# A change to a kernel

A Trainium2 kernel in raw Bass. Each change is traced through the code before it is run; then its result is given, and at the end why.

## The inputs

From the reference program:

~~~python
D_MODEL = 1024
BATCH = 1
SEQ = 256
DEPTH = 2
D_MIX = D_MODEL
SB_HEAD_DIM = 64
SB_HEADS = (D_MIX // 2) // SB_HEAD_DIM
SB_WIDTH = SB_HEADS * SB_HEAD_DIM
SB_BLOCK = 128
GLA_HEADS = 4
GLA_DV = (D_MIX // 2) // GLA_HEADS
GLA_DK = GLA_DV // 2
GLA_K_WIDTH = GLA_HEADS * GLA_DK
GLA_V_WIDTH = GLA_HEADS * GLA_DV
GLA_RANK = 16
GLA_GATE_NORM = 16.0
GLA_CHUNK = 64
D_IN_PROJ = 3 * SB_WIDTH + 2 * GLA_K_WIDTH + 2 * GLA_V_WIDTH + GLA_RANK
N_GROUPS = 4
EXPERTS_PER_GROUP = 8
TOP_K_IN_GROUP = 2
D_EXPERT = 256
N_MOD = 6
EPS = 1e-6
GRID_W = 64
ROPE_THETA = 10000.0
NEG_INF = -1e30
Q_BLOCK = 128
MLA_HEADS = 4
MLA_Q_RANK = 192
MLA_KV_RANK = 128
MLA_NOPE_DIM = 64
MLA_ROPE_DIM = 32
MLA_V_DIM = 64
DIFF_HEADS = 4
DIFF_QK_DIM = 32
DIFF_V_DIM = 64
SWA_Q_HEADS = 4
SWA_KV_HEADS = 2
SWA_GROUP = SWA_Q_HEADS // SWA_KV_HEADS
SWA_HEAD_DIM = 64
WINDOW = 128
SWA_BLOCK = 128
NA_HEADS = 4
NA_HEAD_DIM = 64
NA_ROWS_MAX = 8
NA_COLS = 16
D_FF = 4 * D_MODEL
def setup_inputs(seed=0):
    out = dict(first_inputs(seed))
    for name, value in second_inputs(seed + 1).items():
        if name != "x":
            out[name + "_2"] = value
    return out
def setup_inputs(seed=0):
    import zlib
    import numpy as np
    out = dict(_drawn_inputs(seed))
    spreads = {}
    factors = {'norm_mix': 2.989,
     'b_gk': 2.969,
     'q_gain': 8.0,
     'k_gain': 5.098,
     'gla_gain': 5.491,
     'b_router_grp': 24.198,
     'b_router_exp': 17.467,
     'mla_q_norm_g_2': 13.916,
     'diff_lambda_k1_2': 2.923,
     'diff_lambda_q2_2': 4.029,
     'diff_lambda_k2_2': 8.0,
     'diff_subln_g_2': 8.728,
     'swa_sinks_2': 8.0,
     'norm_ffn': 5.751,
     'mla_kv_norm_g_2': 3.412,
     'na_rpb_2': 4.207,
     'out_g_mla_2': 6.679,
     'out_g_swa_2': 5.666,
     'out_g_na_2': 6.193,
     'norm2_g_2': 3.384}
    for name, (base, spread) in spreads.items():
        noise = np.random.default_rng([zlib.crc32(name.encode()), seed]).standard_normal(out[name].shape)
        drawn = base * np.exp(spread * noise) if base else spread * noise
        out[name] = __import__('jax').numpy.asarray(drawn.astype(out[name].dtype))
    for name, factor in factors.items():
        out[name] = (out[name] * factor).astype(out[name].dtype)
    return out
~~~

## The kernel

This version passes the check below. Parts that the changes do not touch are left out, as marked.

~~~python
import math
from contextlib import ExitStack
import numpy as np
import concourse.bass as bass
from concourse import mybir
F32 = mybir.dt.float32
F32R = mybir.dt.float32r
U32 = mybir.dt.uint32
ALU = mybir.AluOpType
ACT = mybir.ActivationFunctionType
AX = mybir.AxisListType
EPS = 1e-6
NEG = -1e30
RING = 4
SPLIT = 3
CH = 2048
ORDER = {"mix1": "2201210121101234012341234211234123412341234123412341234123412341234",
         "mix2": "0132301201230123021301230130212301230121031302323021310013022213101301232023012302031213"}
def layout(parts):
    at, n = {}, 0
    for name, w in parts:
        at[name] = (n, w)
        n += w
    return at, n
CONSTS = [("ident", 128), ("tri", 128), ("neg1", 128), ("mneg", 128), ("keep", 128), ("glam", 128),
          ("swa", 512), ("nam", 64), ("cos32", 32), ("sin32", 32), ("cos64", 64), ("sin64", 64),
          ("reset", 256), ("iota8", 8), ("ones", 128), ("stri", 128), ("slot", 128)]
PARAMS = [("c", 8)]
# ... lines 29 to 34 left out
C_AT, C_N = layout(CONSTS)
P_AT, P_N = layout(PARAMS)
class Eng:
    def __init__(self, sem):
        self.sem, self.n, self.items = sem, 0, []
    def op(self, fn, *waits, inc=True, chain=True):
        w = [t for t in waits if t is not None]
        if chain and self.n:
            w.append((self.sem, self.n))
        if inc:
            self.n += 1
        self.items.append((w, fn, self.sem if inc else None, 1))
        return (self.sem, self.n)
    def dma(self, fn, sem, value, *waits):
        self.items.append(([t for t in waits if t is not None], fn, sem, 16))
        return (sem, value)
    def begin(self, sem):
        self.outer = (self.items, self.n, self.sem)
        self.items, self.n, self.sem = [], 0, sem
    def end(self, flag, wait, at=None):
        body = self.items
        self.items, self.n, self.sem = self.outer
        item = ("if", flag, wait, body)
        if at is None:
            self.items.append(item)
        else:
            self.items[at] = item
    def now(self):
        return (self.sem, self.n) if self.n else None
    def replay(self, eng, items=None):
        seen = {}
        for waits, fn, sem, by in self.items if items is None else items:
            if waits == "if":
                flag, wait, body = fn, sem, by
                eng.wait_ge(*wait)
                seen[wait[0]] = max(seen.get(wait[0], 0), wait[1])
                with eng.If(eng.value_load(flag, min_val=0, max_val=1) > 0):
                    self.replay(eng, body)
# ... lines 73 to 83 left out
def program(nc, a, out, plan):
    ctx = ExitStack()
    with ctx:
        base = (nc.sbuf_base + 63) // 64 * 64
        top = [base]
        ctx.enter_context(nc.sbuf_tensor("fence", [128, (nc.sbuf_usable_end - base) // 4 - 32], F32))
        def sb(name, shape, dt=F32, at=None):
            if at is None:
                at = top[0]
                top[0] += (int(np.prod(shape[1:])) * 4 + 31) // 32 * 32
                assert top[0] <= nc.sbuf_usable_end
            return nc.alloc_sbuf_tensor_at(name, shape, dt, offset=at)
        def sem(name):
            return ctx.enter_context(nc.semaphore(name))
# ... lines 98 to 103 left out
        sw = sb("sw", [128, SPLIT * 2 * CH], at=top[0] - SPLIT * 2 * CH * 4)
# ... lines 105 to 115 left out
        U_N = 9216
        A_N = (nc.sbuf_usable_end - top[0]) // 128 * 32
# ... lines 118 to 120 left out
        ps = ctx.enter_context(nc.psum_tensor("ps", [128, 8, 512], F32))
        PE, DV, AC, PO, SP = (Eng(sem(f"e_{n}")) for n in ("pe", "dve", "act", "pool", "sp"))
        ENG = (PE, DV, AC, PO)
        def C(name):
            o, w = C_AT[name]
            return cst[:, o:o + w]
        def PR(name, rows=128):
            o, w = P_AT[name]
            return prm[0:rows, o:o + w]
        ident = C("ident")
        def carve(off, *dims, of=ar):
            n = int(np.prod(dims))
            assert off + n <= of.shape[1], (off, n, of.shape)
            v = of[:, off:off + n]
            if len(dims) == 2:
                return v.rearrange("p (a b) -> p a b", b=dims[1])
            if len(dims) == 3:
                return v.rearrange("p (a b c) -> p a b c", b=dims[1], c=dims[2])
            if len(dims) == 4:
                return v.rearrange("p (a b c d) -> p a b c d", b=dims[1], c=dims[2], d=dims[3])
            return v
        def bc(ap, axis, n):
            v = ap.unsqueeze(axis)
            shape = list(v.shape)
            shape[axis] = n
            return v.to_broadcast(shape)
        def V(name, *args, w=(), **kw):
            return DV.op(lambda e: getter(e, name)(*args, **kw), *w)
        table = {}
        def getter(e, name):
            return table[name](e)
        table.update({
            "copy": lambda e: e.tensor_copy, "tt": lambda e: e.tensor_tensor, "ts": lambda e: e.tensor_scalar,
# ... lines 154 to 157 left out
        def G(name, *args, w=(), **kw):
            return PO.op(lambda e: getter(e, name)(*args, **kw), *w)
        def A(out_, in_, func, w=(), **kw):
            return AC.op(lambda e: e.activation(out_, in_, func, **kw), *w)
        def acopy(out_, in_, w=()):
            return AC.op(lambda e: e.activation(out_, in_, ACT.Copy), *w)
        def mm(out_, pairs, w=()):
            t, n = None, len(pairs)
            for i, (l, r) in enumerate(pairs):
                t = PE.op(lambda e, l=l, r=r, i=i: e.matmul(out_, l, r, start=(i == 0), stop=(i == n - 1)),
                          *(w if i == 0 else ()), inc=(i == n - 1), chain=False)
            return t
        def mm1(out_, l, r, start, stop, w=(), inc=False):
            return PE.op(lambda e: e.matmul(out_, l, r, start=start, stop=stop, skip_group_check=True), *w,
                         inc=inc, chain=False)
        def parts3(l, r):
            return [(l[0], r[0]), (l[0], r[1]), (l[1], r[0])]
        def tr(out_, in_, w=(), inc=True):
            k = in_.shape[0]
            return PE.op(lambda e: e.transpose(out_, in_, ident[0:k, 0:k]), *w, inc=inc, chain=False)
        class Banks:
            def __init__(self, lo=0, hi=8):
                self.lo, self.hi, self.at, self.freed = lo, hi, lo, [[] for _ in range(8)]
            def get(self, n=1):
                if self.at + n > self.hi:
                    self.at = self.lo
                b = self.at
                self.at += n
                w = [t for i in range(b, b + n) for t in self.freed[i]]
                for i in range(b, b + n):
                    self.freed[i] = None
                return b, w
            def put(self, b, n, *tokens):
                for i in range(b, b + n):
                    self.freed[i] = [t for t in tokens if t is not None]
        pb = Banks()
        class Stream:
            def __init__(self):
                self.sems = [sem(f"w{i}") for i in range(RING)]
                self.plan, self.raw_free, self.toks, self.tiles = [], [], [], []
                self.at = self.ready = 0
                self.hold = True
                self.spl_free, self.n_spl, self.spl_of = [()] * SPLIT, 0, {}
            def add(self, src, *dims, parts=128, split=True):
                n, slot = len(self.plan), len(self.plan) % RING
                size = int(np.prod(dims))
                tile = ring[0:parts, slot, 0:size]
                self.plan.append((tile, dims, split, parts, size))
                self.raw_free.append(None)
                v = tile.rearrange("p (a b) -> p a b", b=dims[1]) if len(dims) == 2 else tile
                waits = [lambda: self.raw_free[n - RING]] if n >= RING else []
                self.toks.append(SP.dma(lambda e: e.dma_start(v, src), self.sems[slot], 16 * (n // RING + 1), *waits))
            def prepare(self):
                while self.ready < len(self.plan) and self.ready < self.at + SPLIT:
                    n = self.ready
                    tile, dims, split, parts, size = self.plan[n]
                    def shaped(v):
                        return v.rearrange("p (a b) -> p a b", b=dims[1]) if len(dims) == 2 else v
                    if split:
                        if self.hold:
                            return
                        s = self.n_spl % SPLIT
                        if self.spl_free[s] is None:
                            return
                        self.n_spl += 1
                        self.spl_of[n] = s
                        hi, lo = spl[0:parts, s, 0, 0:size], spl[0:parts, s, 1, 0:size]
                        t = AC.op(lambda e, hi=hi, tile=tile: e.activation(hi, tile, ACT.Copy), self.toks[n], *self.spl_free[s], chain=False)
                        t = DV.op(lambda e, hi=hi, lo=lo, tile=tile: e.tensor_tensor(lo, tile, hi, ALU.subtract), t, chain=False)
                        self.spl_free[s] = None
                        self.raw_free[n] = t
                        self.tiles.append(((shaped(hi), shaped(lo)), t))
                    else:
                        self.tiles.append((shaped(tile), self.toks[n]))
                    self.ready += 1
            def release(self):
                self.hold = False
                self.prepare()
            def next(self):
                n = self.at
                self.at += 1
                self.prepare()
                return (*self.tiles[n], n)
            def free(self, n, tok):
                if n in self.spl_of:
                    self.spl_free[self.spl_of[n]] = (tok,)
                else:
                    self.raw_free[n] = tok
                self.prepare()
        W = Stream()
        def barrier():
            toks = [e.now() for e in ENG]
            for e in ENG:
                e.items.append(([t for t in toks if t is not None], None, None, 0))
            pb.freed = [[] for _ in range(8)]
            pb.at = 0
        def merge(gens, order=""):
            live = dict(enumerate(gens))
            def step(q):
                try:
                    next(live[q])
                except StopIteration:
                    del live[q]
# ... lines 261 to 266 left out
        def lanes(order, *gens):
            toks = [PE.now(), AC.now(), DV.now(), PO.now()]
            for e in ENG:
                e.items.append((toks, None, None, 0))
            W.hold = True
            merge(gens, order)
            barrier()
            W.release()
        s_ld = sem("s_ld")
        n_ld = 0
        def load(dst, src, *waits):
            nonlocal n_ld
            n_ld += 16
            SP.dma(lambda e: e.dma_start(dst, src), s_ld, n_ld, *waits)
# ... lines 281 to 283 left out
        LD = (s_ld, n_ld)
# ... lines 285 to 288 left out
        def rstd(dst, ss, dim, w=()):
            n = dst.shape[-1]
            G("ts", dst, ss, 1.0 / dim, EPS, ALU.mult, ALU.add, w=w)
            return G("tt", dst, dst, mh[:, 0:n], ALU.pow)
        sq_tok = {}
        def square(i, c, t):
            h = slice(c * 512, c * 512 + 512)
            sq_tok[i, c] = A(xn[:, i, h], x[:, i, h], ACT.Square, accum_out=st[:, 4 + 2 * i + c:5 + 2 * i + c], w=[t])
        def row_rstd(i):
            G("tt", st[:, i:i + 1], st[:, 4 + 2 * i:5 + 2 * i], st[:, 5 + 2 * i:6 + 2 * i], ALU.add, w=[sq_tok[i, 0], sq_tok[i, 1]])
            return rstd(st[:, 2 + i:3 + i], st[:, i:i + 1], 1024)
        def norm():
            t = [row_rstd(i) for i in range(2)]
            for i in range(2):
                tn = V("ts", xn[:, i, :], x[:, i, :], st[:, 2 + i:3 + i], None, ALU.mult, w=[t[i]])
            return tn
        def norm_T(stage, gain, shift=None, w=()):
            t = [row_rstd(i) for i in range(2)]
            t = [V("ts", dg[:, i, :], ident, st[:, 2 + i:3 + i], None, ALU.mult, w=[t[i]]) for i in range(2)]
            th = to_T(x, stage, gain, shift, w, diag=t)
            W.release()
            return th
        def split2(hi, lo, src, w):
            t = acopy(hi, src, w=w)
            return V("tt", lo, src, hi, ALU.subtract, w=[t])
        def to_T(src, stage, gain, shift, w, split=True, diag=None):
            toks, each = [], []
            for k2 in range(4):
# ... lines 317 to 336 left out
            return toks if split else each
        def rows(wap, c0, cn, k0, kn):
            return wap[:, c0:c0 + cn].rearrange("(p k) n -> p k n", k=8)[:, k0:k0 + kn, :]
        def cols(cn, w, sink, last=False):
            b, bw = pb.get(2)
            done = [None] * 2
            for half in range(2):
                tile, tok, n = W.next()
                for i in range(2):
                    for k in range(4):
                        kk = 4 * half + k
                        pr = parts3([v[:, kk, i * 128:(i + 1) * 128] for v in hT], [v[:, k, :] for v in tile])
                        for q, (l, r) in enumerate(pr):
                            t = mm1(ps[:, b + i, 0:cn], l, r, kk == 0 and q == 0, kk == 7 and q == 2,
                                    w=[tok, w[kk // 2], *bw], inc=(k == 3 and q == 2))
                    done[i] = t
                if half:
                    used = [sink(i, ps[:, b + i, 0:cn], done[i]) for i in range(2)]
                W.hold = W.hold or (last and half == 1)
                W.free(n, t)
            pb.put(b, 2, *used)
            return used
# ... lines 359 to 378 left out
        CACT = V("tt", cact[:, 16:24], cact[:, 8:16], cc, ALU.mult)
        V("memset", ccol[:, :, :], 0.0)
        CACT = V("copy", ccol[:, :, 0:1], cact[:, 16:24].unsqueeze(2))
        s_gb = sem("s_gb")
        def ada_plan(l, blocks):
            for c in blocks:
                for half in range(2):
                    W.add(rows(a["w_ada"][l], c * 512, 512, 4 * half, 4), 4, 512, split=False)
        def gate_bias(l):
            w = DV.now()
            for g, s in ((0, 2), (1, 5)):
                t = AC.dma(lambda e, g=g, s=s: e.dma_start(
                    gate[:, g, :], a["b_ada"][l, s * 1024:(s + 1) * 1024].partition_broadcast(128)),
                    s_gb, 32 * l + 16 * g + 16, w)
            return (s_gb, 32 * l + 32)
# ... lines 394 to 423 left out
        def residual(c, i, p, t, g=None):
            xs = x[:, i, c * 512:(c + 1) * 512]
            if g is None:
                t1 = V("tt", xs, xs, p, ALU.add, w=[t])
                square(i, c, t1)
                return t1
            tmp = xn[:, i, c * 512:(c + 1) * 512]
            t1 = V("tt", tmp, p, gate[:, g, c * 512:(c + 1) * 512], ALU.mult, w=[t])
            square(i, c, V("tt", xs, xs, tmp, ALU.add))
            return t1
        def cols_plan(wap, c0, cn):
            for half in range(2):
                W.add(rows(wap, c0, cn, 4 * half, 4), 4, cn)
        def out_proj(mix, stage, gain, w, g=None):
            tt = to_T(mix, stage, gain, None, w)
            for c in range(2):
                cols(512, tt, lambda i, p, t, c=c: residual(c, i, p, t, g), c == 1)
        def mix1_plan(l):
            win = a["w_in"][l]
            if l == 0:
                ada_plan(0, range(4))
            W.add(rows(win, 3072, 16, 0, 8), 8, 16, split=False)
            for c in (0, 512, 1536, 1024, 2048, 2560):
                cols_plan(win, c, 512)
            ada_plan(l, range(4, 12))
            if l == 0:
                ada_plan(1, range(4))
            for c in range(2):
                cols_plan(a["w_out"][l], c * 512, 512)
# ... lines 453 to 464 left out
            def sink(c):
                return lambda i, p, t: (acopy if i else lambda o, s, w: V("copy", o, s, w=w))(
                    proj[:, i, c * 512:(c + 1) * 512], p, w=[t])
# ... lines 468 to 541 left out
                    def scores(j):
                        pr, ct = slice(64 * j, 64 * j + 64), g
                        kk, qq = qkT[pr, 4 + ct, :], qkT[pr, ct, :]
                        return ((ps[:, b + j, 0:256], kk[:, 0:128], qq), (ps[:, b + j, 256:384], kk[:, 128:256], qq[:, 128:256]))
# ... lines 546 to 662 left out
            def chained(gens):
                for g in gens:
                    yield from g
# ... lines 666 to 670 left out
        def moe_plan(l):
            wg, wu, wd = (a[k][l].rearrange("g e a b -> (g e) a b") for k in ("w_gate", "w_up", "w_down"))
            for e in range(33):
                if e < 32:
                    W.add(wg[e].rearrange("(p k) f -> p k f", k=8), 8, 256)
                    W.add(wu[e].rearrange("(p k) f -> p k f", k=8), 8, 256)
                if e:
                    W.add(wd[e - 1].rearrange("(p k) d -> p k d", k=2), 2, 1024)
            over_at.append(len(SP.items))
            SP.items.append(None)
        def overflow(l, totals, w):
            v = carve(U_N + 3568, 16)
            V("ts", v[:, 0:4], totals, 128.5, None, ALU.is_gt, w=w)
            V("tt", v[:, 4:8], v[:, 0:4], C("iota8")[:, 0:4], ALU.mult)
            V("red", v[:, 8:10], v[:, 0:8].rearrange("p (a b) -> p a b", b=4), AX.X, ALU.add)
            return V("copy", flags[:, l, :], v[:, 8:10])
# ... lines 687 to 718 left out
                def source(eng, q, e):
                    if not group:
                        group.append(eng.value_load(flags[0:1, l, 1:2], min_val=0, max_val=3))
                    v = wv[q][bass.ds(group[0], 1), e, :, :].rearrange("o a b -> (o a) b")
                    return v.rearrange("(p k) f -> p (k f)", p=128)
# ... lines 724 to 753 left out
        def moe(l):
            barrier()
            S = U_N
            stage = carve(S, 8, 256)
            P = carve(S + 2048, 2, 512)
# ... lines 759 to 787 left out
            def top(v):
                for i in range(2):
                    V("max", m8[:, i, :], v[:, i, :])
                    V("maxidx", ixt[:, i, :], m8[:, i, :], v[:, i, :])
                return V("copy", et8, ixt[:, :, :])
# ... lines 793 to 805 left out
            def places(v):
                return V("tt", v.rearrange("p i (g s) -> p (i g) s", s=128), bc(C("slot"), 1, 8),
                         bc(pos.rearrange("p i g -> p (i g)"), 2, 128), ALU.is_equal)
# ... lines 809 to 879 left out
            def turn(e):
                q = e % 2
                for f in range(2):
                    t = tr(ps[:, 4 + q, 128 * f:128 * f + 128], hs[q][:, f::2], w=[h_done[q], aT_done[q]])
                tr_done[q] = t
                src = ps[:, 4 + q, 0:256].rearrange("p (f n) -> p f n", f=2)
                t = AC.op(lambda eng: eng.activation(aT[q][0], src, ACT.Copy), t, aT_free[q], chain=False)
                aT_done[q] = DV.op(lambda eng: eng.tensor_tensor(aT[q][1], src, aT[q][0], ALU.subtract), t, chain=False)
            def back(g, t, i):
                for c in range(2):
                    for z in range(2):
                        tm = mm1(ps[:, 6 + c, :], pT[:, g, 128 * i:128 * i + 128], ys[z][:, 512 * c:512 * c + 512],
                                 z == 0, z == 1, w=[t, *tpT, sc_free[c]], inc=(z == 1))
                    o = xn[:, i, 512 * c:512 * c + 512]
                    if g == 0:
                        sc_free[c] = V("copy", o, ps[:, 6 + c, :], w=[tm])
                    else:
                        sc_free[c] = V("tt", o, o, ps[:, 6 + c, :], ALU.add, w=[tm])
                return tm
            pending = []
            for e in range(33):
# ... lines 901 to 933 left out
                if e and d % 8 == 7:
                    yv = ps[:, 0:2, :].rearrange("p c n -> p (c n)")
                    t = acopy(ys[0], yv, w=[td, ys_free])
                    t = y_free = V("tt", ys[1], yv, ys[0], ALU.subtract, w=[t])
                    pending = [(d // 8, t, i) for i in range(2)]
                W.hold = e == 32
                if n is not None:
                    W.free(n, td)
            for p in pending:
                back(*p)
            rest(l, flag[0], pos, ew)
            gv = gate[:, 1, :]
            for i in range(2):
                for c in range(2):
                    h = slice(512 * c, 512 * c + 512)
                    V("tt", xn[:, i, h], xn[:, i, h], gv[:, h], ALU.mult)
                    square(i, c, V("tt", x[:, i, h], x[:, i, h], xn[:, i, h], ALU.add))
            barrier()
        s_na = sem("s_na")
        n_na = [0]
        def mix2_plan(l):
            for c in range(5):
                cols_plan(a["w_in_2"][l], c * 480, 480)
            W.add(a["mla_w_uq_2"][l][0:128, :], 384, split=False)
            W.add(a["mla_w_uq_2"][l][128:192, :], 384, parts=64, split=False)
            W.add(a["mla_w_uk_2"][l], 256, split=False)
            W.add(a["mla_w_uv_2"][l], 256, split=False)
            for c in range(2):
                cols_plan(a["w_out_2"][l], c * 512, 512)
        def mix2(l):
            barrier()
            proj = carve(0, 2, 2400)
            q3 = carve(4800, 2, 1152)
            naT = carve(7104, 4, 6, 64)
            mix = carve(8640, 2, 1024)
            stage = carve(10688, 8, 256)
            rp = a["na_rpb"][l]
            toks = None
            for s in range(2):
                for h in range(4):
                    src = bass.AP(rp.tensor, rp.offset + 76 + 31 * s + 465 * h, [[1, 64], [31, 6], [1, 64]])
                    n_na[0] += 16
                    toks = AC.dma(lambda e, s=s, h=h, src=src: e.dma_start(naT[64 * s:64 * s + 64, h, :, :], src),
                                  s_na, n_na[0])
            th = norm_T(stage, PR(f"n1{l}"))
            class Lane:
                def __init__(self, n, qk, pt, ptT, tmp):
                    self.bk, self.sm = Banks(2 * n, 2 * n + 2), st[:, 160 + 56 * n:216 + 56 * n]
                    (self.qT, self.kT), self.pt, self.ptT, self.tmp = qk, pt, ptT, tmp
            def hd(ap, d):
                return ap.rearrange("p i (h d) -> p i h d", d=d)
            def na_bias(i, hh):
                v = naT[:, 2 - 2 * hh:4 - 2 * hh, :, :].rearrange("p h r c -> p h (r c)")
                return v[:, ::-1, 128 * i:128 * i + 256][:, :, ::-1]
            def rope(L, dst, src, heads, dim, E=V, w=()):
                hf = dim // 2
                cs, sn = (bc(C(f"{n}{dim}").rearrange("p (i d) -> p i d", i=2), 2, heads) for n in ("cos", "sin"))
                x1, x2 = src[:, :, :, 0:hf], src[:, :, :, hf:dim]
                r1, r2, r3, r4 = (L.tmp(q, heads * hf).rearrange("p i (h d) -> p i h d", d=hf) for q in range(4))
                E("tt", r1, x1, cs, ALU.mult, w=w)
                E("tt", r2, x2, sn, ALU.mult)
                E("tt", r3, x2, cs, ALU.mult)
                E("tt", r4, x1, sn, ALU.mult)
                yield
                E("tt", dst[:, :, :, 0:hf], r1, r2, ALU.subtract)
                L.t = E("tt", dst[:, :, :, hf:dim], r3, r4, ALU.add)
                yield
            LL = Lane(0, (carve(0, 4, 256, of=sw), carve(1024, 4, 256, of=sw)), carve(2048, 4, 256, of=sw),
                      carve(3072, 4, 2, 128, of=sw), lambda q, n: carve(10752 + 128 * q, 2, n, of=sw))
            LD_ = Lane(1, (carve(0, 2, 256, of=hw), carve(512, 2, 256, of=hw)), carve(1024, 4, 256, of=hw),
                       carve(2048, 2, 2, 128, of=hw), lambda q, n: carve(15296 + 512 * q, 2, n))
            LW = Lane(2, (carve(11456, 4, 256), carve(12480, 2, 256)), carve(12992, 4, 256), carve(14016, 4, 2, 128),
                      lambda q, n: carve(12992 + 384 * q, 2, n))
            xc, rq = xn[:, :, 512:864], carve(10688, 2, 384)
            kv = q3[:, :, 640:1024].rearrange("p i (h d) -> p i h d", d=96)
            lam_i = 0.8 - 0.6 * math.exp(-0.3 * l)
            for h in range(4):
                G("tt", naT[:, h, :, :], naT[:, h, :, :], bc(C("nam")[:, ::-1], 1, 6), ALU.add, w=[toks])
            for c in range(5):
                def sink(i, p, t, c=c):
                    o = proj[:, i, c * 480:(c + 1) * 480]
                    return acopy(o, p, w=[t]) if i else V("copy", o, p, w=[t])
                u = cols(480, th, sink)
                if c == 0:
                    sq, sm = carve(4800, 2, 320), LL.sm
                    V("tt", sq, proj[:, :, 0:320], proj[:, :, 0:320], ALU.mult, w=u)
                    V("red", sm[:, 24:26], sq[:, :, 0:192], AX.X, ALU.add)
                    t = V("red", sm[:, 26:28], sq[:, :, 192:320], AX.X, ALU.add)
                    rstd(sm[:, 28:30], sm[:, 24:26], 192, w=[t])
                    t_n = rstd(sm[:, 30:32], sm[:, 26:28], 128)
                    for _ in rope(LW, hd(xc[:, :, 320:352], 32), hd(proj[:, :, 320:352], 32), 1, 32, E=G, w=[*u, th[-1]]):
                        pass
                    t_pe = LW.t
                    sm, lv, tl = LD_.sm, PR(f"lam{l}"), carve(15168, 64)
                    V("tt", tl[:, 0:32], lv[:, 0:32], lv[:, 32:64], ALU.mult)
                    V("tt", tl[:, 32:64], lv[:, 64:96], lv[:, 96:128], ALU.mult)
                    t = V("red", sm[:, 32:34], tl.rearrange("p (a b) -> p a b", b=32), AX.X, ALU.add)
                    t_l = A(sm[:, 34:36], sm[:, 32:34], ACT.Exp, w=[t])
                elif c == 1:
                    for _ in rope(LD_, hd(xn[:, :, 0:512], 32), hd(proj[:, :, 352:864], 32), 16, 32, E=G, w=u):
                        pass
                    sm = LL.sm
                    V("tt", xc[:, :, 0:192], proj[:, :, 0:192], bc(sm[:, 28:30], 2, 192), ALU.mult, w=[t_n])
                    V("tt", xc[:, :, 192:320], proj[:, :, 192:320], bc(sm[:, 30:32], 2, 128), ALU.mult)
                    for i in range(2):
                        V("copy", kv[:, i, :, 64:96], bc(xc[:, i, 320:352], 1, 4), w=[t_pe])
                    sm = LD_.sm
                    V("tt", sm[:, 36:37], sm[:, 35:36], sm[:, 34:35], ALU.subtract, w=[t_l])
                    V("ts", sm[:, 37:38], sm[:, 36:37], -lam_i, None, ALU.add)
                elif c == 3:
                    for _ in rope(LW, hd(rq, 64), hd(proj[:, :, 1120:1504], 64), 6, 64, E=G, w=u):
                        pass
            def transp(L, dst, srcs, w):
                for m0 in range(0, len(srcs), 2):
                    b, bw = L.bk.get()
                    n = srcs[m0](0).shape[-1]
                    grp = srcs[m0:m0 + 2]
                    for m, s in enumerate(grp):
                        for i in range(2):
                            tm = tr(ps[0:n, b, m * 256 + i * 128:m * 256 + i * 128 + 128], s(i), w=[*w, *bw])
                    yield
                    L.t = acopy(dst[0:n, m0:m0 + len(grp), :],
                                ps[0:n, b, 0:256 * len(grp)].rearrange("p (a b) -> p a b", b=256), w=[tm])
                    L.bk.put(b, 1, L.t)
            def attend(L, q, k, scale, w, bias_=None, sink_=None, apart=False):
                sm, pt = L.sm, L.pt
                b, bw = L.bk.get(2)
                done = []
                for h in range(4):
                    o = b + (h % 2 if apart else h // 2), 256 * (h // 2 if apart else h % 2)
                    done.append(mm(ps[:, o[0], o[1]:o[1] + 256], [(q(h), k(h))],
                                   w=[*w, *bw, *([done[h - 2]] if apart and h > 1 else [])]))
                s = ps[:, b:b + 2, :].rearrange("p a (e n) -> p e a n" if apart else "p a (e n) -> p a e n", n=256)
                tm = done[-1]
                yield
                if bias_ is not None:
                    for hh in range(2):
                        V("stt", pt[:, 2 * hh:2 * hh + 2, :], s[:, hh, :, :], scale, bias_(hh), ALU.mult, ALU.add, w=[tm])
                    s, f = pt.rearrange("p (a e) n -> p a e n", e=2), 1.0
                else:
                    f = scale
                V("red", sm[:, 0:4].rearrange("p (a e) -> p a e", e=2), s, AX.X, ALU.max, w=[tm])
                if sink_ is not None:
                    V("tt", sm[:, 0:4], sm[:, 0:4], sink_, ALU.max)
                t = V("ts", sm[:, 0:4], sm[:, 0:4], -f, None, ALU.mult)
                yield
                if sink_ is not None:
                    t = V("tt", sm[:, 8:12], sink_, sm[:, 0:4], ALU.add)
                    A(sm[:, 12:16], sm[:, 8:12], ACT.Exp, w=[t])
                for h in range(4):
                    t = A(pt[:, h, :], s[:, h // 2, h % 2, :], ACT.Exp, bias=sm[:, h:h + 1], scale=f,
                          accum_out=sm[:, 4 + h:5 + h], w=[t])
                L.bk.put(b, 2, t)
                yield
                if sink_ is not None:
                    t = V("tt", sm[:, 4:8], sm[:, 4:8], sm[:, 12:16], ALU.add, w=[t])
                L.t = V("recip", sm[:, 16:20], sm[:, 4:8], w=[t])
            def weigh(L, p4, n, v, w):
                toks = []
                for h0 in range(0, n, 2):
                    b, bw = L.bk.get()
                    for h in range(h0, h0 + 2):
                        for kt in range(2):
                            tm = tr(ps[:, b, (h - h0) * 256 + kt * 128:(h - h0) * 256 + kt * 128 + 128],
                                    p4(h)[:, kt * 128:(kt + 1) * 128], w=[*w, *bw])
                    o = L.ptT[:, h0:h0 + 2, :, :].rearrange("p a b c -> p (a b c)")
                    yield
                    t = V("copy", o, ps[:, b, :], w=[tm]) if h0 else acopy(o, ps[:, b, :], w=[tm])
                    L.bk.put(b, 1, t)
                    toks.append(t)
                yield
                b, bw = L.bk.get()
                for h in range(n):
                    tm = mm(ps[:, b, h * 64:h * 64 + 64], [(L.ptT[:, h, kt, :], v(kt, h)) for kt in range(2)], w=[*toks, *bw])
                yield
                L.o = b, tm
            def heads_out(L, i, c0):
                b, tm = L.o
                L.t = V("tt", mix[:, i, c0:c0 + 256].rearrange("p (h d) -> p h d", d=64),
                        ps[:, b, 0:256].rearrange("p (h d) -> p h d", d=64), bc(L.sm[:, 16:20], 2, 64), ALU.mult, w=[tm])
                L.bk.put(b, 1, L.t)
            def group_norm(L, c0):
                sm, m = L.sm, mix[:, :, c0:c0 + 256]
                sq = L.pt.rearrange("p a b -> p (a b)")[:, 0:512].rearrange("p (i n) -> p i n", i=2)
                V("tt", sq, m, m, ALU.mult)
                t = V("red", sm[:, 20:22], sq, AX.X, ALU.add)
                yield
                t = rstd(sm[:, 22:24], sm[:, 20:22], 256, w=[t])
                yield
                V("tt", m, m, bc(sm[:, 22:24], 2, 256), ALU.mult, w=[t])
            def tile_of(i):
                return slice(i * 128, i * 128 + 128)
            def latent():
                L = LL
                cT, ckT = carve(4096, 2, 256, of=sw), carve(4608, 256, of=sw)
                b, bw = L.bk.get(2)
                for i in range(2):
                    for m, (o, wd_) in enumerate(((0, 128), (128, 64), (192, 128))):
                        tm = tr(ps[0:wd_, b + m // 2, (m % 2) * 256 + i * 128:(m % 2) * 256 + i * 128 + 128],
                                xc[:, i, o:o + wd_], w=bw)
                yield
                V("ts", cT[:, 0, :], ps[:, b, 0:256], PR(f"mq{l}")[:, 0:1], None, ALU.mult, w=[tm])
                V("ts", cT[0:64, 1, :], ps[0:64, b, 256:512], PR(f"mq{l}", 64)[:, 1:2], None, ALU.mult)
                t = V("ts", ckT, ps[:, b + 1, 0:256], PR(f"mkv{l}"), None, ALU.mult)
                L.bk.put(b, 2, t)
                yield
                w0, k0, n0 = W.next()
                w1, k1, n1 = W.next()
                w2, k2, n2 = W.next()
                w3, k3, n3 = W.next()
                for i in range(2):
                    ts_ = tile_of(i)
                    b, bw = L.bk.get(2)
                    mm(ps[:, b, 0:384], [(cT[:, 0, ts_], w0), (cT[0:64, 1, ts_], w1)], w=[t, k0, k1, *bw])
                    mm(ps[:, b + 1, 0:256], [(ckT[:, ts_], w2)], w=[k2])
                    tm = mm(ps[:, b + 1, 256:512], [(ckT[:, ts_], w3)], w=[k3])
                    yield
                    V("copy", q3[:, i, 0:384], ps[:, b, 0:384], w=[tm])
                    tv = acopy(q3[:, i, 384:640], ps[:, b + 1, 256:512], w=[tm])
                    yield
                    t1 = V("copy", q3[:, i, 640:1024].rearrange("p (h d) -> p h d", d=96)[:, :, 0:64],
                           ps[:, b + 1, 0:256].rearrange("p (h d) -> p h d", d=64), w=[tv])
                    L.bk.put(b, 2, tv, t1)
                    yield
                for n in (n0, n1, n2, n3):
                    W.free(n, tm)
                qv = q3[:, :, 0:384].rearrange("p i (h d) -> p i h d", d=96)
                yield from rope(L, qv[:, :, :, 64:96], qv[:, :, :, 64:96], 4, 32)
                t = L.t
                yield from transp(L, L.qT, [lambda i, h=h: q3[:, i, h * 96:h * 96 + 96] for h in range(4)], [t])
                yield from transp(L, L.kT, [lambda i, h=h: q3[:, i, 640 + h * 96:736 + h * 96] for h in range(4)], [t])
                yield
                for i in range(2):
                    ts_ = tile_of(i)
                    yield from attend(L, lambda h: L.qT[0:96, h, ts_], lambda h: L.kT[0:96, h, :], 96 ** -0.5, [L.t])
                    yield from weigh(L, lambda h: L.pt[:, h, :], 4, lambda kt, h: q3[:, kt, 384 + h * 64:448 + h * 64], [L.t, tv])
                    heads_out(L, i, 0)
                    yield
                yield from group_norm(L, 0)
            def differential():
                L = LD_
                yield from transp(L, L.qT, [lambda i, m=m: xn[:, i, m * 128:(m + 1) * 128] for m in range(2)], [])
                yield from transp(L, L.kT, [lambda i, m=m: xn[:, i, 256 + m * 128:256 + (m + 1) * 128] for m in range(2)], [])
                yield
                D.update(qT=L.qT, kT=L.kT, lam=L.sm[:, 37:38], t=L.t)
                yield from maps(L, 0, carve(2560, 4, 256, of=hw))
            D = {}
            def maps(L, m, wd_):
                sm = L.sm
                while not D:
                    yield
                L.t = D["t"]
                for i in range(2):
                    ts_ = tile_of(i)
                    def qs(h):
                        return slice(32 * h, 32 * h + 32)
                    yield from attend(L, lambda h: D["qT"][qs(h), m, ts_], lambda h: D["kT"][qs(h), m, :], 32 ** -0.5, [L.t],
                                      apart=True)
                    s4 = sm[:, 16:20].rearrange("p (h c) -> p h c", c=2)
                    V("ts", s4[:, :, 1], s4[:, :, 1], D["lam"], None, ALU.mult)
                    for h in range(2):
                        V("ts", wd_[:, h, :], L.pt[:, 2 * h + 1, :], sm[:, 17 + 2 * h:18 + 2 * h], None, ALU.mult)
# ... lines 1196 to 1217 left out
            def window():
                L = LW
# ... lines 1220 to 1232 left out
            def neighbourhood():
                L = Lane(3, (carve(6656, 4, 256, of=sw), carve(7680, 4, 256, of=sw)), carve(8704, 4, 256, of=sw),
# ... lines 1235 to 1251 left out
        def mlp_plan(l):
            wd = a["w_down_2"][l].rearrange("(f p) d -> p f d", p=128)
            for c in range(9):
                if c < 8:
                    cols_plan(a["w_up_2"][l], c * 512, 512)
                if c:
                    for f2 in (2 * c - 2, 2 * c - 1):
                        W.add(wd[:, 2 * f2:2 * f2 + 2, :], 2, 1024)
# ... lines 1260 to 1302 left out
        def final(normed):
            barrier()
            t = DV.now()
            if normed:
                fin = carve(0, 1024)
                load(fin, a["final_norm_g_2"].partition_broadcast(128), t, PE.now())
                for i in range(2):
                    t = row_rstd(i)
                    t = V("stt", xn[:, i, :], x[:, i, :], st[:, 2 + i:3 + i], fin, ALU.mult, ALU.mult, w=[t, (s_ld, n_ld)])
            src = xn if normed else x
            tok = SP.dma(lambda e: e.dma_start(out.rearrange("b (i p) d -> p (b i) d", p=128), src[:, :, :]), s_out, 16, t)
            SP.items.append(([tok], None, None, 0))
# ... lines 1315 to 1338 left out
        def _(eng):
            SP.replay(eng)
        @block.tensor
        def _(eng):
            PE.replay(eng)
        @block.vector
        def _(eng):
            DV.replay(eng)
        @block.scalar
        def _(eng):
            AC.replay(eng)
        @block.gpsimd
        def _(eng):
            PO.replay(eng)
# ... lines 1353 to 1379 left out
def params(a):
    z = {}
    def pk(v):
        return v.reshape(128, 8)
    def row(v, n=128):
        return np.broadcast_to(v.reshape(1, -1), (n, v.size))
# ... lines 1386 to 1388 left out
    for l in range(2):
        z[f"nm{l}"], z[f"nf{l}"] = pk(a["norm_mix"][l]), pk(a["norm_ffn"][l])
        z[f"bgk{l}"] = a["b_gk"][l].reshape(2, 128).T
        z[f"qg{l}"] = np.tile(a["q_gain"][l], 2).reshape(128, 1)
        z[f"kg{l}"] = np.tile(a["k_gain"][l], 2).reshape(128, 1)
        z[f"mg{l}"] = pk(np.concatenate([one, np.tile(a["gla_gain"][l], 4)]))
# ... lines 1395 to 1401 left out
        z[f"m2g{l}"] = pk(np.concatenate([a["out_g_mla_2"][l], np.tile(a["diff_subln_g_2"][l], 4), a["out_g_swa_2"][l],
# ... lines 1403 to 1406 left out
PLAN = [("mix1", 0), ("moe", 0), ("mix1", 1), ("moe", 1), ("mix2", 0), ("mlp", 0), ("mix2", 1), ("mlp", 1), ("final", 0)]
_INS = ["x", "b_ada", "w_ada", "w_in", "w_out", "w_gate", "w_up", "w_down", "w_in_2", "mla_w_uq_2", "mla_w_uk_2",
        "mla_w_uv_2", "na_rpb_2", "w_out_2", "w_up_2", "w_down_2", "final_norm_g_2"]
def kernel(**inputs):
# ... lines 1411 to 1420 left out
    for name, v in host.items():
        arrays[f"in_{name}"] = v
        aps[name] = nc.dram_tensor(f"in_{name}", v.shape, _mybir.dt.from_np(v.dtype), kind="ExternalInput").ap()
    aps["na_rpb"] = aps["na_rpb_2"]
    out = nc.dram_tensor("out_0", (1, 256, 1024), F32, kind="ExternalOutput").ap()
# ... lines 1426 to 1429 left out
~~~

## The check

Each version is built for the chip and then run in the instruction-level simulator with its race detector on. The run must end, and the outputs must be finite and agree with the reference within bounds. A version can fail by a data race, a semaphore race, a deadlock, NaN or inf, wrong values, a read of memory that it has not written, or a refusal by the build. The simulator fills memory that was never written with NaN and refuses most reads of bytes that still belong to an earlier tile.

## Change 1, to the kernel above

~~~diff
--- before.py
+++ after.py
@@ -196,7 +196,7 @@
                 self.sems = [sem(f"w{i}") for i in range(RING)]
                 self.plan, self.raw_free, self.toks, self.tiles = [], [], [], []
                 self.at = self.ready = 0
-                self.hold = True
+                self.hold, self.end = True, 1 << 30
                 self.spl_free, self.n_spl, self.spl_of = [()] * SPLIT, 0, {}
             def add(self, src, *dims, parts=128, split=True):
                 n, slot = len(self.plan), len(self.plan) % RING
@@ -214,7 +214,7 @@
                     def shaped(v):
                         return v.rearrange("p (a b) -> p a b", b=dims[1]) if len(dims) == 2 else v
                     if split:
-                        if self.hold:
+                        if self.hold or n >= self.end:
                             return
                         s = self.n_spl % SPLIT
                         if self.spl_free[s] is None:
@@ -231,7 +231,7 @@
                         self.tiles.append((shaped(tile), self.toks[n]))
                     self.ready += 1
             def release(self):
-                self.hold = False
+                self.hold, self.end = False, 1 << 30
                 self.prepare()
             def next(self):
                 n = self.at
@@ -954,10 +954,11 @@
         def mix2_plan(l):
             for c in range(5):
                 cols_plan(a["w_in_2"][l], c * 480, 480)
-            W.add(a["mla_w_uq_2"][l][0:128, :], 384, split=False)
-            W.add(a["mla_w_uq_2"][l][128:192, :], 384, parts=64, split=False)
-            W.add(a["mla_w_uk_2"][l], 256, split=False)
-            W.add(a["mla_w_uv_2"][l], 256, split=False)
+                if c == 3:
+                    W.add(a["mla_w_uq_2"][l][0:128, :], 384, split=False)
+                    W.add(a["mla_w_uq_2"][l][128:192, :], 384, parts=64, split=False)
+                    W.add(a["mla_w_uk_2"][l], 256, split=False)
+                    W.add(a["mla_w_uv_2"][l], 256, split=False)
             for c in range(2):
                 cols_plan(a["w_out_2"][l], c * 512, 512)
         def mix2(l):
@@ -999,7 +1000,7 @@
                 L.t = E("tt", dst[:, :, :, hf:dim], r3, r4, ALU.add)
                 yield
             LL = Lane(0, (carve(0, 4, 256, of=sw), carve(1024, 4, 256, of=sw)), carve(2048, 4, 256, of=sw),
-                      carve(3072, 4, 2, 128, of=sw), lambda q, n: carve(10752 + 128 * q, 2, n, of=sw))
+                      carve(3072, 4, 2, 128, of=sw), lambda q, n: carve(15296 + 128 * q, 2, n))
             LD_ = Lane(1, (carve(0, 2, 256, of=hw), carve(512, 2, 256, of=hw)), carve(1024, 4, 256, of=hw),
                        carve(2048, 2, 2, 128, of=hw), lambda q, n: carve(15296 + 512 * q, 2, n))
             LW = Lane(2, (carve(11456, 4, 256), carve(12480, 2, 256)), carve(12992, 4, 256), carve(14016, 4, 2, 128),
@@ -1013,6 +1014,8 @@
                 def sink(i, p, t, c=c):
                     o = proj[:, i, c * 480:(c + 1) * 480]
                     return acopy(o, p, w=[t]) if i else V("copy", o, p, w=[t])
+                if c == 4:
+                    W.end = W.at + 2
                 u = cols(480, th, sink)
                 if c == 0:
                     sq, sm = carve(4800, 2, 320), LL.sm
@@ -1034,14 +1037,43 @@
                         pass
                     sm = LL.sm
                     V("tt", xc[:, :, 0:192], proj[:, :, 0:192], bc(sm[:, 28:30], 2, 192), ALU.mult, w=[t_n])
-                    V("tt", xc[:, :, 192:320], proj[:, :, 192:320], bc(sm[:, 30:32], 2, 128), ALU.mult)
+                    t_c = V("tt", xc[:, :, 192:320], proj[:, :, 192:320], bc(sm[:, 30:32], 2, 128), ALU.mult)
                     for i in range(2):
                         V("copy", kv[:, i, :, 64:96], bc(xc[:, i, 320:352], 1, 4), w=[t_pe])
                     sm = LD_.sm
                     V("tt", sm[:, 36:37], sm[:, 35:36], sm[:, 34:35], ALU.subtract, w=[t_l])
                     V("ts", sm[:, 37:38], sm[:, 36:37], -lam_i, None, ALU.add)
+                elif c == 2:
+                    cT, ckT = carve(8640, 2, 256), carve(9152, 256)
+                    b, bw = pb.get(2)
+                    for i in range(2):
+                        for m, (o, wd_) in enumerate(((0, 128), (128, 64), (192, 128))):
+                            tm = tr(ps[0:wd_, b + m // 2, (m % 2) * 256 + i * 128:(m % 2) * 256 + i * 128 + 128],
+                                    xc[:, i, o:o + wd_], w=[t_c, *bw])
+                    V("ts", cT[:, 0, :], ps[:, b, 0:256], PR(f"mq{l}")[:, 0:1], None, ALU.mult, w=[tm])
+                    V("ts", cT[0:64, 1, :], ps[0:64, b, 256:512], PR(f"mq{l}", 64)[:, 1:2], None, ALU.mult)
+                    t_c = V("ts", ckT, ps[:, b + 1, 0:256], PR(f"mkv{l}"), None, ALU.mult)
+                    pb.put(b, 2, t_c)
                 elif c == 3:
                     for _ in rope(LW, hd(rq, 64), hd(proj[:, :, 1120:1504], 64), 6, 64, E=G, w=u):
+                        pass
+                    lw = [W.next() for _ in range(4)]
+                    (w0, k0, _), (w1, k1, _), (w2, k2, _), (w3, k3, _) = lw
+                    for i in range(2):
+                        ts_ = slice(i * 128, i * 128 + 128)
+                        b, bw = pb.get(2)
+                        mm(ps[:, b, 0:384], [(cT[:, 0, ts_], w0), (cT[0:64, 1, ts_], w1)], w=[t_c, k0, k1, *bw])
+                        mm(ps[:, b + 1, 0:256], [(ckT[:, ts_], w2)], w=[k2])
+                        tm = mm(ps[:, b + 1, 256:512], [(ckT[:, ts_], w3)], w=[k3])
+                        V("copy", q3[:, i, 0:384], ps[:, b, 0:384], w=[tm])
+                        t = acopy(q3[:, i, 384:640], ps[:, b + 1, 256:512], w=[tm])
+                        t = V("copy", q3[:, i, 640:1024].rearrange("p (h d) -> p h d", d=96)[:, :, 0:64],
+                              ps[:, b + 1, 0:256].rearrange("p (h d) -> p h d", d=64), w=[t])
+                        pb.put(b, 2, t)
+                    for v in lw:
+                        W.free(v[2], tm)
+                    qv = q3[:, :, 0:384].rearrange("p i (h d) -> p i h d", d=96)
+                    for _ in rope(LL, qv[:, :, :, 64:96], qv[:, :, :, 64:96], 4, 32, w=[LD_.t]):
                         pass
             def transp(L, dst, srcs, w):
                 for m0 in range(0, len(srcs), 2):
@@ -1125,48 +1157,13 @@
                 return slice(i * 128, i * 128 + 128)
             def latent():
                 L = LL
-                cT, ckT = carve(4096, 2, 256, of=sw), carve(4608, 256, of=sw)
-                b, bw = L.bk.get(2)
-                for i in range(2):
-                    for m, (o, wd_) in enumerate(((0, 128), (128, 64), (192, 128))):
-                        tm = tr(ps[0:wd_, b + m // 2, (m % 2) * 256 + i * 128:(m % 2) * 256 + i * 128 + 128],
-                                xc[:, i, o:o + wd_], w=bw)
-                yield
-                V("ts", cT[:, 0, :], ps[:, b, 0:256], PR(f"mq{l}")[:, 0:1], None, ALU.mult, w=[tm])
-                V("ts", cT[0:64, 1, :], ps[0:64, b, 256:512], PR(f"mq{l}", 64)[:, 1:2], None, ALU.mult)
-                t = V("ts", ckT, ps[:, b + 1, 0:256], PR(f"mkv{l}"), None, ALU.mult)
-                L.bk.put(b, 2, t)
-                yield
-                w0, k0, n0 = W.next()
-                w1, k1, n1 = W.next()
-                w2, k2, n2 = W.next()
-                w3, k3, n3 = W.next()
-                for i in range(2):
-                    ts_ = tile_of(i)
-                    b, bw = L.bk.get(2)
-                    mm(ps[:, b, 0:384], [(cT[:, 0, ts_], w0), (cT[0:64, 1, ts_], w1)], w=[t, k0, k1, *bw])
-                    mm(ps[:, b + 1, 0:256], [(ckT[:, ts_], w2)], w=[k2])
-                    tm = mm(ps[:, b + 1, 256:512], [(ckT[:, ts_], w3)], w=[k3])
-                    yield
-                    V("copy", q3[:, i, 0:384], ps[:, b, 0:384], w=[tm])
-                    tv = acopy(q3[:, i, 384:640], ps[:, b + 1, 256:512], w=[tm])
-                    yield
-                    t1 = V("copy", q3[:, i, 640:1024].rearrange("p (h d) -> p h d", d=96)[:, :, 0:64],
-                           ps[:, b + 1, 0:256].rearrange("p (h d) -> p h d", d=64), w=[tv])
-                    L.bk.put(b, 2, tv, t1)
-                    yield
-                for n in (n0, n1, n2, n3):
-                    W.free(n, tm)
-                qv = q3[:, :, 0:384].rearrange("p i (h d) -> p i h d", d=96)
-                yield from rope(L, qv[:, :, :, 64:96], qv[:, :, :, 64:96], 4, 32)
-                t = L.t
-                yield from transp(L, L.qT, [lambda i, h=h: q3[:, i, h * 96:h * 96 + 96] for h in range(4)], [t])
-                yield from transp(L, L.kT, [lambda i, h=h: q3[:, i, 640 + h * 96:736 + h * 96] for h in range(4)], [t])
+                yield from transp(L, L.qT, [lambda i, h=h: q3[:, i, h * 96:h * 96 + 96] for h in range(4)], [])
+                yield from transp(L, L.kT, [lambda i, h=h: q3[:, i, 640 + h * 96:736 + h * 96] for h in range(4)], [])
                 yield
                 for i in range(2):
                     ts_ = tile_of(i)
                     yield from attend(L, lambda h: L.qT[0:96, h, ts_], lambda h: L.kT[0:96, h, :], 96 ** -0.5, [L.t])
-                    yield from weigh(L, lambda h: L.pt[:, h, :], 4, lambda kt, h: q3[:, kt, 384 + h * 64:448 + h * 64], [L.t, tv])
+                    yield from weigh(L, lambda h: L.pt[:, h, :], 4, lambda kt, h: q3[:, kt, 384 + h * 64:448 + h * 64], [L.t])
                     heads_out(L, i, 0)
                     yield
                 yield from group_norm(L, 0)
~~~

### Trace

1. The diff, hunk by hunk.
 - `Stream.__init__`, `prepare`, `release`: a new bound `end`, starting at `1 << 30`. A split tile with `n >= self.end` is not prepared, and `release` resets the bound.
 - `mix2_plan`: the four unsplit MLA weights move from after c=4 to after c=3.
 - `LL` tmp moves from `sw` 10752 to arena 15296, 128 floats per q.
 - The c loop: at c == 4, `W.end = W.at + 2` before `cols`.
 - c == 1: names `t_c`.
 - c == 2: new transposes into two `pb` banks, with `cT` at arena 8640 and `ckT` at 9152.
 - c == 3: takes four tiles with `W.next()`, runs the matmuls, copies into `q3`, frees the tiles and runs rope on DVE.
 - `latent`: loses that work and the token `tv`.

2. Tile order. Number the tiles of one mix2 from 0. c=0..3 are 0-7, the MLA weights 8-11, c=4 is 12-13, and `w_out_2` is 14-17. Consumption is eight tiles by `cols`, four by the new `next()` calls, two by c=4, then four by `out_proj`. The orders agree.

3. New arena operands. `cT` covers 8640-9151 and `ckT` 9152-9407, inside `mix` (8640-10687), which is first written in the lanes. `naT` ends at 7104+1536=8640, so they do not overlap. LL tmp has 4 heads of hf 16, 2*64=128 floats per q, so 15296-15807. It overlaps LD_'s tmp, which Pool used at c == 1; the new rope carries `w=[LD_.t]`, the token of Pool's last instruction in that rope. `tl` ends at 15232. These places close.

4. PSUM. Printed `pb.get(2)` calls, relative to the position at c=0: c0, c1, c2, the c==2 transposes, c3, the i=0 matmuls, the i=1 matmuls, c4. Four pairs rotate, so each pair returns after four gets with the tokens of its `put`. Inside the i loop, DVE reads bank b while ACT reads b+1, and the later DVE read of b+1 waits for ACT's token. `pb.put(b, 2, t)` has a DVE token issued after both other reads. Every operand here is legal: PE reads SBUF and writes PSUM, and DVE and ACT evacuate fp32. No collision is found.

5. Reads of `q3` and `xc`. The transposes wait for `t_c`, the last DVE write of `xc[0:320]`. The ACT write of `q3[384:640]` overlaps the old `sq` scratch, but it waits for `tm`, a matmul behind the later DVE token `t_c`. The dropped `tv` and the empty list in `transp` are covered by `lanes`, which puts `[PE.now(), AC.now(), DV.now(), PO.now()]` on every engine in `ENG` before the generators. Closed.

6. Could the split of tile 12, queued on ACT during the `next()` calls, deadlock? It waits for DMA 12, which waits for `raw_free[8]`, the final `tm` on PE. PE needs `t_c`, weights 8-11 and two bank pairs freed by earlier `cols` sinks. DMA 11 waits for tile 7's split, which was queued earlier. None of these needs the ACT copies queued behind the split, so the queue advances.

7. Does `W.end` keep the `w_out_2` tiles out of the split slots? `prepare` runs `while ... self.ready < self.at + SPLIT` with SPLIT=3, and `next` raises `at` before calling it.
 - First trip: after tile 0 is taken, `at`=1 and the limit is 4.
 - Middle trip: after tile 7 is freed, `at`=8 and the limit is 11, so unsplit tiles 8, 9, 10 become ready. All three split slots are then free, because `W.free` has given back every one of 0-7.
 - c == 3, first `next`: `at`=9, limit 12, tile 11.
 - Second: `at`=10, limit 13, tile 12 is split.
 - Third: `at`=11, limit 14, tile 13 is split.
 - Fourth: `at`=12, limit 15, tile 14 is split into the third slot. Here `hold` is False since `norm_T`'s `W.release()`, and `end` is still `1 << 30`.

 Only afterwards, at c == 4, does `W.end = W.at + 2` give 14. It stops tile 15, but tile 14 is already in `self.tiles` and `ready` is 15. The bound comes one tile too late.

8. Is that slot overwritten? The allocation of `spl` is left out; its indexing `spl[0:parts, s, 0/1, 0:size]` and `sw` at `top[0] - SPLIT * 2 * CH * 4` with exactly SPLIT*2*CH floats indicate that `sw` overlays it. A slot is then 4096 floats, and tile 14 (4x512) fills all of its hi and lo.
 - Printed plans: mix1 splits 16 tiles and moe 96, twice over, making 224. In mix2 l=0, 8+2 come before tile 14, so its split number is 234, and 234 mod 3 = 0: slot 0, `sw` 0-4095.
 - LL's `qT` (0), `kT` (1024), `pt` (2048) and `ptT` (3072) cover 0-4095 exactly.
 - If left-out tiles shifted the count, slots 1 and 2 are written too: the neighbourhood lane has 6656, 7680 and 8704.

9. Was this safe before? Formerly the four unsplit tiles followed c=4. Split tile 14 could come into range only in `latent`'s `next()` calls, where `lanes` had set `W.hold = True`. It was split only at `W.release()` after the lanes. Moving the four calls out of the lanes removed that protection.

10. What follows from the overwrite? `out_proj` calls `W.next()` and gets the stored views and old token of tile 14; nothing splits it again. Its first half-product for c=0 uses attention data in place of weights. Is it a race? The start wait in `lanes` orders the split before the lane writes, and its closing `barrier()` orders those writes before `out_proj`'s reads. All bytes are written and finite, so neither a race nor an unwritten read arises. The residual columns 0-511 become wrong and pass on through the MLP.

11. Weighing. Banks, tokens, operands and queue progress closed in steps 3-6. The fault of steps 7-10 is fixed by construction order and occurs on every schedule. The overlay of `spl` by `sw` is inferred. The forecast is that the run ends with finite but wrong values.

Verdict before the run: it gives wrong values (chance of passing: 6 in 100).

### Result

The version read memory that it had not written, or went out of bounds.

~~~text
RuntimeError: Attempt to read data for sbuf tensor spl_54 (id: 12) accessed memory that's potentially conflicting with
  - sw_55 (line 95, 
~~~

## Trying a fix

Steps 7 and 8 found this fault: the read of `spl_54` meets bytes of `sw_55`, the overlay of line 95, where tile 14's split lies. The message is cut after "line 95,". The simulator refuses the read that step 10 expected to give wrong values. The bound must precede the four `next()` calls.

~~~diff
--- before.py
+++ after.py
@@ -1015,6 +1015,6 @@
                     o = proj[:, i, c * 480:(c + 1) * 480]
                     return acopy(o, p, w=[t]) if i else V("copy", o, p, w=[t])
-                if c == 4:
-                    W.end = W.at + 2
+                if c == 3:
+                    W.end = W.at + 8
                 u = cols(480, th, sink)
                 if c == 0:
~~~

At c == 3 `W.at` is 6, so `end` is 14 before any of the four MLA `next()` calls; `ready` is then at most 9. Tiles 12 and 13 still split for c == 4, while tile 14 waits for `W.release()` after the lanes, which also resets the bound. No new wait cycle appears. The risk left is a second fault in the shortened latent lane or the left-out lines that the refused read hid; the printed operands close. Chance of passing: 88 in 100.

The patched version passed the check.

The pass shows that the early bound removes the refused read and that none was hidden behind it; the patched version was not run on a chip. It cures the fault and gives up only tile 14's early split. Two corrections: "the overlay of line 95" names the `return` in `sb`, which serves every such tensor, and "must precede the four" is too strong, since a bound set just before the fourth call suffices.

## Why change 1 failed

The deciding rule is the check's: most reads of bytes that still belong to another tile are refused, even when they are written and ordered. Before the change, `W.hold = True` in `lanes` covered the four calls, so no split could start there. That `mix2` runs its generators through `lanes` stands in left-out lines; both this and the patch's hold on tile 14 until `W.release()` rest on it. The refused read is likely `out_proj`'s matmul on the stored views. By the code, a chip would multiply attention data as weights, so it would be harmed too (not run).

The trace in hindsight. Step 10 went wrong: "All bytes are written and finite, so neither a race nor an unwritten read arises." That the bytes are written and ordered is true, but the step did not ask under which name they were written. `sw = sb("sw", ...)` makes a second tensor over the area that step 8 itself identified with `spl`, so a read through `spl` of bytes last written through `sw` is refused, and the run stops before any output can be compared. Step 11 inherited this and forecast finite wrong values.

The cause in steps 7 to 9 stands. The closures in steps 3 to 6 concern lines that the patched version keeps, and no fault appeared there.

To carry over. When consumption of a prefetching stream moves earlier, step its look-ahead through every `next()` and check that the bound is set before the call that brings into reach the first tile whose slot is reused as scratch. If that slot is overwritten through another tensor name, ask first whether the checker refuses the read.
